# A change to a kernel

A Trainium2 kernel in raw Bass. Each change is traced through the code before it is run; then its result is given, and at the end why.

## The inputs

From the reference program:

~~~python
D_MODEL = 1024
BATCH = 1
SEQ = 256
DEPTH = 2
GRID_W = 64
CTX_LEN = 256
N_MIXERS = 4
N_MOD = 9
BLOCK_Q = 128
ROPE_BASE = 10000.0
EPS = 1e-6
NEG_INF = -1e30
D_FF = 2816
GQA_HEADS = 16
GQA_KV_HEADS = 4
GQA_HEAD_DIM = 64
GQA_WINDOW = 128
DIFF_HEADS = 8
DIFF_HEAD_DIM = 64
HGRN_HEADS = 8
HGRN_KEY_DIM = 128
HGRN_VAL_DIM = D_MODEL // HGRN_HEADS
HGRN_CHUNK = 64
MLA_HEADS = 16
MLA_Q_LORA = 256
MLA_KV_LORA = 256
MLA_NOPE = 64
MLA_ROPE = 32
MLA_V_DIM = 64
RET_HEADS = 4
RET_DK = 128
RET_DV = 128
RET_CHUNK = 128
RET_THETA = 10000.0
DIL_HEADS = 8
DIL_DH = 64
DIL_PATTERNS = ((128, 1), (512, 4), (2048, 16))
DIL_BLOCK = 128
ROPE_THETA = 500000.0
ROT_DIM = DIL_DH // 4
GLA_HEADS = 4
GLA_DK = (D_MODEL // 2) // GLA_HEADS
GLA_DV = D_MODEL // GLA_HEADS
GLA_LOWRANK = 16
GLA_TAU = 16.0
GLA_CHUNK = 64
FFN_HIDDEN = 2816
EVEN_IN = sum(EVEN_SIZES)
EVEN_MIX = RET_HEADS * RET_DV + DIL_HEADS * DIL_DH
GLA_IN = sum(GLA_SIZES)
GLA_MIX = GLA_HEADS * GLA_DV
def setup_inputs(seed=0):
    out = dict(first_inputs(seed))
    for name, value in second_inputs(seed + 1).items():
        if name != "x":
            out[name + "_2"] = value
    return out
def setup_inputs(seed=0):
    import zlib
    import numpy as np
    out = dict(_drawn_inputs(seed))
    spreads = {}
    factors = {'gqa_sinks': 8.0, 'diff_subln_w': 2.794, 'gla_b_a_2': 2.782}
    for name, (base, spread) in spreads.items():
        noise = np.random.default_rng([zlib.crc32(name.encode()), seed]).standard_normal(out[name].shape)
        drawn = base * np.exp(spread * noise) if base else spread * noise
        out[name] = jnp.asarray(drawn.astype(out[name].dtype))
    for name, factor in factors.items():
        out[name] = (out[name] * factor).astype(out[name].dtype)
    return out
~~~

## The kernel

This version passes the check below. Parts that the changes do not touch are left out, as marked.

~~~python
import math
from contextlib import ExitStack
import numpy as np
import concourse.bass as bass
from concourse import mybir
F32 = mybir.dt.float32
F32R = mybir.dt.float32r
U32 = mybir.dt.uint32
ACTF = mybir.ActivationFunctionType
ALU = mybir.AluOpType
AX = mybir.AxisListType
P = 128
S = 256
D = 1024
DT = D // P
# ... lines 16 to 21 left out
H_GQA, KV_GQA, HD = 16, 4, 64
# ... lines 23 to 25 left out
H_GLA, GLA_DV, GLA_C, GLA_R = 4, 256, 64, 16
# ... lines 27 to 37 left out
def rope_angles(kind):
    pos = np.arange(S, dtype=np.float32)
    if kind == "axial":
# ... lines 41 to 43 left out
        return np.tile(ang, (1, 2)).T
# ... lines 45 to 50 left out
    one = np.concatenate([ang, ang, np.zeros((S, 48), np.float32)], -1)
    return np.tile(one, (1, 2)).T
def constants():
    c = {}
    i, j = np.arange(S)[:, None], np.arange(S)[None, :]
    for kind in ("axial", "ret", "dil"):
        ang = rope_angles(kind).astype(np.float32)
        c[f"{kind}_cos"], c[f"{kind}_sin"] = np.cos(ang), np.sin(ang)
    c["axial_rot"] = rope_rotation(64, 16, 64)
    c["ret_rot"] = rope_rotation(128, 64, 128)
    c["dil_rot"] = rope_rotation(16, 8, 64)
    swap = np.zeros((P, P), np.float32)
    swap[np.arange(P), (np.arange(P) + 64) % P] = 1.0
# ... lines 64 to 71 stand in the diff
        count += (dist >= 0) & (dist <= window) & (dist % dil == 0)
    c["dil_mask"] = np.where(count > 0, np.log(np.maximum(count, 1)) * 8.0, NEG).reshape(2, P, S).transpose(1, 0, 2)
    decay = np.zeros((P, H_RET, 384))
    for h in range(H_RET):
        log_g = np.log(1.0 - 2.0 ** (-5.0 - h))
        m = np.where(dist >= 0, np.exp(log_g * np.maximum(dist, 0)), 0.0).T * 128 ** -0.5
# ... lines 78 to 80 left out
    a, b = np.arange(P)[:, None], np.arange(P)[None, :]
    inside = (a // GLA_C == b // GLA_C) & (a <= b)
    c["gla_sum"] = inside / 16.0
    c["gla_mask"] = np.tile(inside, (1, 2)).astype(np.uint32)
    return {k: np.ascontiguousarray(v.astype(v.dtype if v.dtype == np.uint32 else np.float32)) for k, v in c.items()}
COLS = {"norm_w": 48, "final_norm_w": 8, "ada_b": 144, "pre2": 16, "mix2": 16, "post2": 16, "final2": 8,
        "subln": 1, "sinks": 16}
COL_AT = dict(zip(COLS, np.cumsum([0] + list(COLS.values()))[:-1].tolist()))
N_COLS = sum(COLS.values())
class Gemm:
    def __init__(self, kind, iters, k, t, src, rhs=None, ready=None, dst=None, gate=None, hid0=0, i0=0, ada=None):
        self.kind, self.iters, self.k, self.t, self.src, self.rhs, self.ready = kind, iters, k, t, src, rhs, ready
# ... lines 93 to 102 left out
def build(nc, A):
    ctx = ExitStack()
    with ctx:
        def sem(name):
            return ctx.enter_context(nc.semaphore(name))
        def sb(name, shape, dt=F32, stack=ctx):
            return stack.enter_context(nc.sbuf_tensor(name, shape, dt))
        xT = sb("xT", [P, DT, 2 * S])
        XH = sb("XH", [P, DT, 2 * S], F32R)
        XL = sb("XL", [P, DT, 2 * S], F32R)
# ... lines 113 to 119 left out
        cols = sb("cols", [P, N_COLS])
# ... lines 121 to 125 left out
        ident = sb("ident", [P, P])
# ... lines 127 to 135 left out
        def arena(*specs):
            stack = ExitStack()
            got = [sb(n, s, d, stack) for n, s, d in specs]
            stack.close()
            return got
        HH, HL = arena(("HH", [P, FT, 2 * S], F32R), ("HL", [P, FT, 2 * S], F32R))
# ... lines 142 to 151 stand in the diff
            ("d_zero", [P, 1], F32), *rope_t("d"), *att_tiles("d"))
        (r_proj, r_vn, r_o, l_o, r_rt, r_mask, r_dmask, r_sm, r_cos, r_sin, r_rot, l_cos, l_sin, l_rot, *l_att) = arena(
            ("r_proj", [P, 28, S], F32), ("r_vn", [P, 2, 1024], F32), ("r_o", [P, 4, S], F32), ("l_o", [P, 2, 512], F32),
            ("r_rt", [P, 2, S], F32), ("r_mask", [P, 4, 384], F32), ("r_dmask", [P, 2, S], F32),
            ("r_sm", [P, 2, 384], F32), *rope_t("r"), *rope_t("l"), *att_tiles("l"))
        (a_proj, a_vn, a_kn, a_o, a_la, a_zm, a_b, a_el, a_st, a_sm, a_sum, a_mask, a_low, a_w2, a_ba,
         a_wr, a_wh, a_wl) = arena(
            ("a_proj", [P, 24, S], F32), ("a_vn", [P, 2, 1024], F32), ("a_kn", [P, 2, 512], F32),
            ("a_o", [P, 8, S], F32), ("a_la", [P, 2, 512], F32), ("a_zm", [P, 2, 512], F32),
            ("a_b", [P, 4, S], F32), ("a_el", [P, 4, S], F32),
            ("a_st", [P, 2, 3, S], F32), ("a_sm", [P, 2, S], F32), ("a_sum", [P, P], F32), ("a_mask", [P, S], U32),
            ("a_low", [GLA_R, S], F32), ("a_w2", [GLA_R, 512], F32), ("a_ba", [1, 512], F32),
# ... lines 164 to 170 stand in the diff
        ada_rows = sem("ada_rows")
        ada_turned = sem("ada_turned")
        ada_out = sem("ada_out")
        c_high, c_low = sem("c_high"), sem("c_low")
# ... lines 175 to 180 left out
        act_bank = sem("act_bank")
        dve_bank = sem("dve_bank")
# ... lines 183 to 193 left out
        tables = sem("tables")
# ... lines 195 to 201 left out
        def add(g):
# ... lines 203 to 235 left out
        def ffn(n, t, gate, wg, wu, wd, ada=((KH, None),)):
            wg, wu, wd = rows(wg), rows(wu), rows(wd)
            ready, hid0, i0 = (lambda k: (n_low, n["h0"] + k + 1)), state["hid"], 0
            for iters, tile in ada:
                def src(i, kind, b, i0=i0, tile=tile):
# ... lines 241 to 251 left out
        def proj(n, w, iters, t, dst, col0=0):
# ... lines 253 to 261 left out
        mix_out = [sem(f"mix_out{m}") for m in range(4)]
# ... lines 263 to 277 left out
        last = (2 * ADA_TILES - A2) // 4
# ... lines 279 to 306 left out
            return (*after, j + 4 - g.n) if after else None
        following = {id(g): nxt for g, nxt in zip(gemms, gemms[1:] + [None])}
        def res_tile(g, i, b):
            return i * 2 + b // 2 if g.k == KH else i * 4 + b
# ... lines 311 to 329 stand in the diff
                for t in range(2):
                    jobs.append(dict(
                        maps=[(d_q[64 * m:64 * m + 64, h, t * P:(t + 1) * P], d_kv[64 * m:64 * m + 64, h, :]) for m in range(2)],
                        nk=512, mask=d_zero[:, :].to_broadcast([P, 512]), head=None, v=[d_vn[:, j, h * P:(h + 1) * P] for j in range(4)],
                        o=h, t=t, c0=h * P, width=P, last=False))
            return jobs
        def dil_jobs():
            jobs = []
            for h in range(H_DIL):
                qb = 64 * (h % 2)
                for t in range(2):
                    jobs.append(dict(
                        maps=[(r_proj[qb:qb + 64, 16 + h // 2, t * P:(t + 1) * P], r_proj[qb:qb + 64, 20 + h // 2, :])],
                        nk=256, mask=r_dmask[:, t, :], head=None,
# ... lines 344 to 346 left out
        class Att:
            def __init__(self, name, jobs, tiles, cols_o, onat, sink=False, x0=0, out=None, squares=None):
                self.jobs, (self.s, self.p, self.pt, self.small) = jobs, tiles
                self.cols, self.sink, self.onat, self.x0, self.squares = cols_o, sink, onat, x0, squares
                self.scores = sem(f"{name}_scores")
                self.max = sem(f"{name}_max")
                self.exp = sem(f"{name}_exp")
                self.norm = sem(f"{name}_norm")
                self.turned = sem(f"{name}_turned")
                self.pt_ready = sem(f"{name}_pt_ready")
                self.o_done = sem(f"{name}_o_done")
                self.o_read = sem(f"{name}_o_read")
                self.o_turned = sem(f"{name}_o_turned")
                self.o_high = sem(f"{name}_o_high")
                self.o_free = out
# ... lines 362 to 374 stand in the diff
        rope_tmp = {0: g_rt, 1: d_rt, 2: r_rt}
        rot_done = [sem(f"rot_done{m}") for m in range(3)]
        rot_read = [sem(f"rot_read{m}") for m in range(3)]
        roped = [sem(f"roped{m}") for m in range(3)]
        v_turned = [sem(f"v_turned{m}") for m in range(4)]
        v_stored = [sem(f"v_stored{m}") for m in range(4)]
        kswap = sem("kswap")
        kswap_stored = sem("kswap_stored")
        def v_groups(m):
# ... lines 384 to 390 stand in the diff
            if m == 2:
                for t in range(2):
                    for tile0, c0 in ((8, 0), (24, 512)):
                        out.append(([r_proj[:, tile0 + i, t * P:(t + 1) * P] for i in range(4)],
                                    r_vn[:, t, c0:c0 + 512].rearrange("p (g n) -> p g n", g=4)))
            if m == 3:
                for t in range(2):
                    for c0 in (0, 4):
                        out.append(([a_proj[:, 8 + c0 + i, t * P:(t + 1) * P] for i in range(4)],
                                    a_vn[:, t, c0 * P:c0 * P + 512].rearrange("p (g n) -> p g n", g=4)))
# ... lines 401 to 423 left out
        last_proj = {}
        seen = None
        for kind, what in steps:
# ... lines 427 to 430 left out
        consts = {0: [(g_cos, "axial_cos"), (g_sin, "axial_sin"), (g_rot, "axial_rot"), (g_swap, "swap"), (g_mask, "gqa_mask")],
# ... lines 432 to 435 left out
        tables_at = {}
# ... lines 437 to 443 left out
        def _(sp):
            for g in gemms:
                def load(i):
                    for j, (kind, b) in enumerate(g.order):
                        if g.p0 > 0 or not isinstance(i, int):
                            sp.wait_ge(split_done, i * g.n + (g.p0 + j - 3))
                        sp.dma_start(raw[:, j % 4, 0:g.k, :] if kind == "w" else wide(raw, j % 4), g.src(i, kind, b)).then_inc(raw_ready[j % 4], 16)
# ... lines 451 to 454 left out
        def _(pool):
            pool.dma_start(cols[:, :], A["cols"]).then_inc(in_loaded, 16)
            pool.dma_start(csil[:, :, :], A["c_cols"]).then_inc(in_loaded, 16)
            pool.dma_start(ident[:, :], A["ident"]).then_inc(in_loaded, 16)
            pool.dma_start(xT[:, :, :], A["xT"].rearrange("(k p) n -> p k n", p=P)).then_inc(x_loaded, 16)
            def load_tables(m):
                pool.wait_ge(arena_free, turn_before_mix[m])
                for dst, name in consts[m]:
                    if name is None:
                        pool.wait_ge(gs["zero"], 1)
                        pool.dma_start(a_wr[:, :, 0:GLA_R], rows(A["gla_w_in_2"][0])[:, :, 3072:3072 + GLA_R]).then_inc(tables, 16)
                    else:
# ... lines 467 to 475 stand in the diff
            pe.wait_ge(setup_done, 1)
            pe.wait_ge(c_high, 1)
            pe.wait_ge(c_low, 1)
            pe.wait_ge(fold_ready, 1)
# ... lines 480 to 495 left out
            def piece(g, i, j, b, first):
# ... lines 497 to 504 left out
                else:
                    out = bank[b]
                    pe.wait_ge(dve_bank if a else act_bank, 2 * (g.e0 + i) + (1 + b // 2))
# ... lines 508 to 540 left out
            def rotate(m):
                for n, (src, tile, rot, _, _) in enumerate(ropes[m]):
                    if n >= 4:
                        pe.wait_ge(rot_read[m], n - 3)
                    nc.tensor.matmul(bank[n % 4][:, 0:S], rot[:, :], src[:, tile, 0:S], start=True,
                                     stop=True).then_inc(rot_done[m], 1)
# ... lines 547 to 553 left out
            def attention(a):
                jobs, n = a.jobs, len(a.jobs)
                for s in range(n + 5):
                    if s < n:
                        j = jobs[s]
                        if s >= 2:
                            pe.wait_ge(a.max, len(j["maps"]) * (s - 1))
                        for m, (q, k) in enumerate(j["maps"]):
                            nc.tensor.matmul(bank[2 * (s % 2) + m][:, 0:j["nk"]], q, k, start=True,
                                             stop=True).then_inc(a.scores, 1)
                    if 2 <= s < n + 2:
                        j = jobs[s - 2]
                        two = len(j["maps"]) == 2
                        pe.wait_ge(a.norm if two else a.exp, s - 1)
                        if s >= 4:
                            pe.wait_ge(a.pt_ready, s - 3)
                        probs = a.p[:, s % 2, :] if two else a.logits(s - 2)
                        for c in range(j["nk"] // P):
                            last = nc.tensor.transpose(bank[4 + s % 2][:, c * P:(c + 1) * P], probs[:, c * P:(c + 1) * P], ident[:, :])
                        last.then_inc(a.turned, 1)
                    if 3 <= s < n + 3:
                        j = jobs[s - 3]
                        pe.wait_ge(a.pt_ready, s - 2)
                        if s >= 5:
                            pe.wait_ge(a.o_read, s - 4)
                        nk = j["nk"] // P
                        for c in range(nk):
                            last = nc.tensor.matmul(bank[6 + (s - 3) % 2][:, 0:j["width"]], a.pt[:, (s - 3) % 2, c * P:(c + 1) * P],
                                                    j["v"][c], start=(c == 0), stop=(c == nk - 1))
                        last.then_inc(a.o_done, 1)
                    if s >= 5 and jobs[s - 5]["last"]:
                        o = jobs[s - 5]["o"]
                        pe.wait_ge(a.o_read, s - 4)
                        if o >= 2:
                            pe.wait_ge(a.o_free, o - 1)
                        for t in range(a.cols // P):
                            last = nc.tensor.transpose(bank[1 + 2 * (o % 2)][:, t * P:(t + 1) * P],
                                                       a.onat[:, t, o * P:(o + 1) * P], ident[:, :])
                        last.then_inc(a.o_turned, 1)
                if a.squares is None:
                    pe.wait_ge(a.o_free, jobs[-1]["o"] + 1)
            def head_norm(h):
                w = S if h.joined else 2 * S
                def stat(c, src, b, done):
# ... lines 598 to 600 left out
                    else:
                        last = nc.tensor.matmul(bank[b][:, 0:w], ones_e[:, :], src, start=True, stop=True)
                    last.then_inc(done, 1)
                for step in range(h.chunks + 1):
# ... lines 605 to 608 left out
                    if step == 0:
                        continue
                    c = step - 1
                    pe.wait_ge(h.squared, c + 1)
# ... lines 613 to 630 stand in the diff
                pe.wait_ge(lam_prod, 1)
                nc.tensor.matmul(bank[4][:, 0:2], ones_1[0:64, :], d_lw[0:64, 8:10], start=True, stop=True).then_inc(lam_sum, 1)
                rotate(1)
                turn_v(1)
                pe.wait_ge(v_stored[1], 8)
                pe.wait_ge(lam_exp, 1)
                pe.wait_ge(roped[1], len(ropes[1]))
                attention(dif)
                for h in range(H_DIFF):
                    pe.wait_ge(dif_scaled, 1 + h // 4)
                    for t in range(2):
                        c0 = (h % 2) * S + t * P
# ... lines 643 to 645 left out
            def mix2():
                pe.wait_ge(tables, tables_at[2])
# ... lines 648 to 651 left out
                pe.wait_ge(roped[2], len(ropes[2]))
# ... lines 653 to 669 left out
            def mix3():
# ... lines 671 to 684 left out
                for h in range(H_GLA):
                    for t in range(2):
                        c0 = (h % 2) * S + t * P
# ... lines 688 to 697 left out
                for h in range(H_GLA):
# ... lines 699 to 718 left out
                    for e in range(2):
# ... lines 720 to 723 left out
                        for n in range(1, 4):
                            c0 = e * 256 + n * 64
# ... lines 726 to 739 left out
        def _(act):
            count = [0]
            def link(ins):
                count[0] += 1
                ins.then_inc(act_self, 1)
                act.wait_ge(act_self, count[0])
# ... lines 746 to 822 left out
            def attention(a):
                jobs, n = a.jobs, len(a.jobs)
                for s in range(n + 6):
                    if 2 <= s < n + 2:
                        nk = jobs[s - 2]["nk"]
                        act.wait_ge(a.turned, s - 1)
                        nc.scalar.activation(a.pt[:, s % 2, 0:nk], bank[4 + s % 2][:, 0:nk], ACTF.Copy).then_inc(a.pt_ready, 1)
                    if s < n:
                        nm, sm = len(jobs[s]["maps"]), a.small[:, s, :]
                        act.wait_ge(a.max, nm * s + nm)
                        for m in range(nm):
                            last = nc.scalar.activation(a.logits(s, m), a.logits(s, m), ACTF.Exp, bias=sm[:, m:m + 1],
                                                        scale=HD ** -0.5, accum_out=sm[:, 2 + m:3 + m])
                        if a.sink:
                            c = COL_AT["sinks"] + jobs[s]["head"]
                            last = nc.scalar.activation(sm[:, 4:5], cols[:, c:c + 1], ACTF.Exp, bias=sm[:, 0:1])
                        last.then_inc(a.exp, 1)
                    if a.squares is not None and 5 <= s < n + 5:
                        j = jobs[s - 5]
                        act.wait_ge(a.o_read, s - 4)
                        if s >= 13:
                            act.wait_ge(a.squared, s - 12)
                        i = s - 5
                        nc.scalar.activation(sq[:, (i // 4) % 2, (i % 4) * P:(i % 4 + 1) * P], a.onat[:, j["t"], j["c0"]:j["c0"] + P],
                                             ACTF.Square, accum_out=a.squares[:, j["t"] * 8 + j["o"]:j["t"] * 8 + j["o"] + 1]).then_inc(a.squared, 1)
                    if a.squares is None and s >= 6 and jobs[s - 6]["last"]:
                        o = jobs[s - 6]["o"]
                        act.wait_ge(a.o_turned, o + 1)
                        nc.scalar.activation(XH[:, a.x0 + o, 0:a.cols], bank[1 + 2 * (o % 2)][:, 0:a.cols], ACTF.Copy).then_inc(a.o_high, 1)
            def head_norm(h):
                def squares(c):
# ... lines 854 to 856 left out
                    nc.scalar.activation(sq[:, c % 2, :].rearrange("p (e n) -> p e n", e=2), h.data[:, 2 * c:2 * c + 2, :],
                                         ACTF.Square).then_inc(h.squared, 1)
                    src, t0 = h.gate
                    if c >= 2:
                        act.wait_ge(h.gated, c - 1)
                    nc.scalar.activation(sg[:, c % 2, :].rearrange("p (e n) -> p e n", e=2),
                                         src[:, t0 + 2 * c:t0 + 2 * c + 2, :], ACTF.Silu).then_inc(h.sig, 1)
                squares(0)
                for c in range(h.chunks):
# ... lines 866 to 869 left out
                    nc.scalar.activation(tn[:, c % 2, 0:w], bank[2 + c % 2][:, 0:w], ACTF.Sqrt, bias=eps[:, 0:1]).then_inc(h.root, 1)
                    act.wait_ge(h.gated, c + 1)
                    nc.scalar.activation(XH[:, h.x0 + 2 * c:h.x0 + 2 * c + 2, 0:S], h.data[:, 2 * c:2 * c + 2, :],
                                         ACTF.Copy).then_inc(h.high, 1)
            def mix0():
                act.wait_ge(act_bank, 2 * (last_proj[0].e0 + last_proj[0].iters) + 2)
                store_v(0)
# ... lines 877 to 883 stand in the diff
                store_v(1)
                attention(dif)
                act.wait_ge(dif.squared, len(dif.jobs))
                nc.scalar.activation(d_ss[:, :], d_ss[:, :], ACTF.Sqrt, scale=1.0 / P, bias=eps[:, 0:1]).then_inc(dif_root, 1)
                for i in range(4):
                    act.wait_ge(dif_turned, i + 1)
                    nc.scalar.activation(XH[:, 2 * i:2 * i + 2, 0:S], bank[i][:, :].rearrange("p (e n) -> p e n", e=2), ACTF.Copy,
                                         scale=d_lw[:, 0:1]).then_inc(dif_high, 1)
            def mix2():
                store_v(2)
                for h in range(H_RET):
                    act.wait_ge(ret_o, h + 1)
                    nc.scalar.activation(r_o[:, h, :], bank[2 + h % 2][:, 0:256], ACTF.Copy).then_inc(mix_in[2], 1)
                head_norm(hn[2])
                attention(dil)
            def mix3():
                act.wait_ge(gs["low"], 1)
                nc.scalar.activation(a_low[:, :], bank[4][0:GLA_R, 0:S], ACTF.Copy).then_inc(gs["lowc"], 1)
# ... lines 902 to 904 left out
                nc.scalar.activation(a_la[:, :, :], a_la[:, :, :], ACTF.Ln, bias=ones_1[:, 0:1]).then_inc(gs["ln"], 1)
                act.wait_ge(gs["bs"], 1)
                nc.scalar.activation(a_eb[:, :, :], a_b[:, :, :], ACTF.Exp).then_inc(gs["eb"], 1)
                act.wait_ge(gs["bd"], 1)
                nc.scalar.activation(a_en[:, :, :], a_b[:, :, :], ACTF.Exp, scale=-1.0).then_inc(gs["eb"], 1)
                nc.scalar.activation(a_el[:, :, :], a_el[:, :, :], ACTF.Exp).then_inc(gs["el"], 1)
                for t in range(2):
                    act.wait_ge(gs["kturn"], t + 1)
                    nc.scalar.activation(a_kn[:, t, :], bank[6 + t][:, :], ACTF.Copy).then_inc(gs["kstore"], 1)
                for h in range(H_GLA):
                    act.wait_ge(gs["o"], h + 1)
                    nc.scalar.activation(a_o[:, 2 * h:2 * h + 2, :], bank[6 + h % 2][:, :].rearrange("p (e n) -> p e n", e=2),
                                         ACTF.Copy).then_inc(mix_in[3], 1)
# ... lines 918 to 935 left out
        def _(dve):
            count = [0]
            def link(ins):
                count[0] += 1
                ins.then_inc(dve_self, 1)
                dve.wait_ge(dve_self, count[0])
# ... lines 942 to 961 left out
            def ada_store(g, i):
                tile = i * 4 + g.ada
                dve.wait_ge(ada_turned, i + (g.a0 + 1))
                bias = cols[:, bass.ds(tile + ab, 4)].rearrange("p (n o) -> p n o", o=1).to_broadcast([P, 4, 2])
# ... lines 966 to 987 left out
            def body(g, i, after):
                q, t = i * g.n + g.p0, g.t
                down = g.k == KH
                for j, (kind, b) in enumerate(g.order):
# ... lines 992 to 997 left out
                    if g.kind == "up":
                        half = b // 2
# ... lines 1000 to 1008 left out
                    if g.kind == "res" and (b % 2 or not down):
                        dve.wait_ge(piece_done, q + (j + 1))
                        d = res_tile(g, i, b)
                        src = bank[4 + (b // 2 if down else b % 2)]
# ... lines 1013 to 1072 left out
            def rotate(m):
                tmp = rope_tmp[m]
                dve.wait_ge(tables, tables_at[m])
                for n, (src, tile, _, cos, sin) in enumerate(ropes[m]):
                    dve.wait_ge(rot_done[m], n + 1)
                    x = src[:, tile, 0:S]
                    if n >= 2:
                        dve.wait_ge(roped[m], n - 1)
                    nc.vector.tensor_tensor(tmp[:, n % 2, :], bank[n % 4][:, 0:S], sin[:, :], ALU.mult).then_inc(rot_read[m], 1)
                    link(nc.vector.tensor_tensor(x, x, cos[:, :], ALU.mult))
                    nc.vector.tensor_tensor(x, x, tmp[:, n % 2, :], ALU.add).then_inc(roped[m], 1)
            def attention(a):
                jobs, n = a.jobs, len(a.jobs)
                for s in range(n + 7):
                    if 1 <= s <= n:
                        nm, sm, nk = len(jobs[s - 1]["maps"]), a.small[:, s - 1, :], jobs[s - 1]["nk"]
# ... lines 1089 to 1100 left out
                    if 4 <= s < n + 4:
# ... lines 1102 to 1104 left out
                        nc.vector.tensor_scalar(a.onat[:, j["t"], j["c0"]:j["c0"] + j["width"]], bank[6 + (s - 4) % 2][:, 0:j["width"]],
                                                sm[:, 6:7], None, ALU.mult).then_inc(a.o_read, 1)
                    if s < n:
                        j = jobs[s]
                        nm, sm, nk = len(j["maps"]), a.small[:, s, :], j["nk"]
                        if nm == 2 and s >= 2:
                            dve.wait_ge(a.norm, s - 1)
                        if nm == 1 and s >= 4:
                            dve.wait_ge(a.turned, s - 3)
                        for m in range(nm):
                            dve.wait_ge(a.scores, nm * s + m + 1)
# ... lines 1116 to 1118 left out
                            if a.sink:
                                nc.vector.tensor_scalar(sm[:, 0:1], sm[:, 6:7], -HD ** -0.5, g_nsink[:, j["head"]:j["head"] + 1],
                                                        ALU.mult, ALU.min).then_inc(a.max, 1)
                            else:
                                nc.vector.tensor_scalar(sm[:, m:m + 1], sm[:, 6 + m:7 + m], -HD ** -0.5, None, ALU.mult).then_inc(a.max, 1)
                    if a.squares is None and s >= 7 and jobs[s - 7]["last"]:
                        o = jobs[s - 7]["o"]
                        dve.wait_ge(a.o_high, o + 1)
                        nc.vector.tensor_tensor(XL[:, a.x0 + o, 0:a.cols], bank[1 + 2 * (o % 2)][:, 0:a.cols],
                                                XH[:, a.x0 + o, 0:a.cols].bitcast(F32), ALU.subtract).then_inc(a.o_free, 1)
            def head_norm(h):
                def centre(c):
                    d = h.data[:, 2 * c:2 * c + 2, :]
                    dve.wait_ge(h.mean, c + 1)
                    nc.vector.tensor_tensor(d, d, stat_of(h, bank[c % 2][:, :]), ALU.subtract).then_inc(h.centred, 1)
                centre(0)
                for c in range(h.chunks):
# ... lines 1136 to 1140 left out
                    link(nc.vector.tensor_tensor(d, d, sg[:, c % 2, :].rearrange("p (e n) -> p e n", e=2), ALU.mult))
                    dve.wait_ge(h.root, c + 1)
                    link(nc.vector.reciprocal(r, r))
                    nc.vector.tensor_tensor(d, d, stat_of(h, tn[:, c % 2, :]), ALU.mult).then_inc(h.gated, 1)
# ... lines 1145 to 1155 stand in the diff
                nc.vector.tensor_tensor(d_lw[0:64, 8:10], lp[:, :, 0], lp[:, :, 1], ALU.mult).then_inc(lam_prod, 1)
                c = COL_AT["subln"]
                nc.vector.tensor_scalar(d_lw[:, 0:1], cols[:, c:c + 1], 1.0 - LAMBDA_INIT, None, ALU.mult)
                link(nc.vector.memset(d_zero[:, :], 0.0))
                dve.wait_ge(lam_exp, 1)
                link(nc.vector.tensor_tensor(d_lw[:, 13:14], d_lw[:, 11:12], d_lw[:, 10:11], ALU.subtract))
                link(nc.vector.tensor_scalar(d_lw[:, 14:15], d_lw[:, 13:14], -LAMBDA_INIT, None, ALU.add))
                rotate(1)
                attention(dif)
                dve.wait_ge(dif_root, 1)
                link(nc.vector.reciprocal(d_ss[:, :], d_ss[:, :]))
                for half in range(2):
                    o = d_o[:, :, half * 512:half * 512 + 512].rearrange("p t (h n) -> p t h n", h=4)
                    inv = d_ss[:, :].rearrange("p (t h o) -> p t h o", t=2, o=1)[:, :, 4 * half:4 * half + 4, :]
                    nc.vector.tensor_tensor(o, o, inv.to_broadcast([P, 2, 4, P]), ALU.mult).then_inc(dif_scaled, 1)
                for i in range(4):
                    dve.wait_ge(dif_high, i + 1)
                    nc.vector.scalar_tensor_tensor(
                        out=XL[:, 2 * i:2 * i + 2, 0:S], in0=bank[i][:, :].rearrange("p (e n) -> p e n", e=2), scalar=d_lw[:, 0:1],
                        in1=XH[:, 2 * i:2 * i + 2, 0:S].bitcast(F32), op0=ALU.mult, op1=ALU.subtract).then_inc(mix_out[1], 2)
            def mix2():
                rotate(2)
                for h in range(H_RET):
# ... lines 1179 to 1181 left out
                    nc.vector.tensor_tensor(r_sm[:, h % 2, :], bank[h % 2][:, 0:384], r_mask[:, h, :], ALU.mult).then_inc(ret_masked, 1)
                head_norm(hn[2])
                attention(dil)
            def mix3():
                dve.wait_ge(tables, tables_at[3])
                link(nc.vector.tensor_copy(a_wh[:, :, :], a_wr[:, :, :]))
                nc.vector.tensor_tensor(a_wl[:, :, :], a_wr[:, :, :], a_wh[:, :, :].bitcast(F32), ALU.subtract).then_inc(gs["wsplit"], 1)
# ... lines 1189 to 1213 left out
                for h in range(H_GLA):
# ... lines 1215 to 1218 left out
                    for n in range(3):
# ... lines 1220 to 1222 left out
                        else:
                            dve.wait_ge(gs["st"], 3 * h + n)
                            c0 = n * GLA_C + GLA_C - 1
# ... lines 1226 to 1270 left out
~~~

## The check

Each version is built for the chip and then run in the instruction-level simulator with its race detector on. The run must end, and the outputs must be finite and agree with the reference within bounds. A version can fail by a data race, a semaphore race, a deadlock, NaN or inf, wrong values, a read of memory that it has not written, or a refusal by the build. The simulator fills memory that was never written with NaN and refuses most reads of bytes that still belong to an earlier tile. The race detector takes semaphore waits and drains, with what follows from them, as order. Queue order serves between TensorE's matmuls and transposes, except in the row-tile case below; on another engine it does not order a compute instruction's write after an earlier compute instruction's read, whatever the distance. It also counts as data races, when nothing orders them, two engines on one PSUM bank and 32-partition quadrant, reads included; two matmuls from different row tiles of one tiling mode into one bank and quadrant; and two Pool instructions in which different Q7 cores both read or both write the same 16 partitions, the cores being counted from each operand's start partition. A wait on an engine's compute instruction covers its earlier compute instructions. Most reads of SBUF or PSUM bytes last written under another tensor's name are refused, padding included.

## Change 1, to the kernel above

~~~diff
--- before.py
+++ after.py
@@ -64,8 +64,7 @@
     c["swap"] = swap
     c["ident"] = np.eye(P, dtype=np.float32)
     band = np.where(np.abs(i - j) <= 128, 0.0, NEG)
-    full = np.concatenate([band, np.zeros((S, S))], 1)
-    c["gqa_mask"] = full.reshape(2, P, 2 * S).transpose(1, 0, 2)
+    c["gqa_mask"] = np.stack([band[0:P, P:S], band[P:S, 0:P]], 1)
     dist = i - j
     count = np.zeros((S, S))
     for window, dil in ((128, 1), (512, 4), (2048, 16)):
@@ -142,10 +141,14 @@
         att_tiles = lambda n: [(f"{n}_s", [P, 4, 512], F32), (f"{n}_p", [P, 2, 512], F32),
                                (f"{n}_pt", [P, 2, 512], F32), (f"{n}_small", [P, 64, 8], F32)]
         rope_t = lambda n: [(f"{n}_cos", [P, S], F32), (f"{n}_sin", [P, S], F32), (f"{n}_rot", [P, P], F32)]
-        (g_proj, g_ks, g_vn, g_o, g_mask, g_swap, g_rt, g_nsink, g_cos, g_sin, g_rot, *g_att) = arena(
-            ("g_proj", [P, 12, 2 * S], F32), ("g_ks", [P, 2, 2 * S], F32), ("g_vn", [P, 4, 256], F32),
-            ("g_o", [P, 4, 1024], F32), ("g_mask", [P, 2, 512], F32), ("g_swap", [P, P], F32), ("g_rt", [P, 2, S], F32),
-            ("g_nsink", [P, 16], F32), *rope_t("g"), *att_tiles("g"))
+        (g_proj, g_ks, g_vn, g_o, g_mask, g_maskr, g_identr, g_swap, g_rt, g_rc, g_nsink, g_cos, g_sin, g_rot, g_p, g_pt,
+         g_max, g_nm, g_es, g_den) = arena(
+            ("g_proj", [P, 12, 2 * S], F32), ("g_ks", [P, 2, 2 * S], F32), ("g_vn", [P, 4, KV_GQA, HD + 2], F32),
+            ("g_o", [P, 4, 1024], F32), ("g_mask", [P, 2, P], F32), ("g_maskr", [P, 2, P], F32R), ("g_identr", [P, P], F32R),
+            ("g_swap", [P, P], F32), ("g_rt", [P, 2, 2 * S], F32), ("g_rc", [P, 2, 2 * S], F32),
+            ("g_nsink", [P, 16], F32), *rope_t("g"),
+            ("g_p", [P, 2, 2, 512], F32), ("g_pt", [P, 2, 2, 512], F32), ("g_max", [P, 2, 4], F32),
+            ("g_nm", [P, 2, 4], F32), ("g_es", [P, 24, 4], F32), ("g_den", [P, 2, 4], F32))
         (d_q, d_kv, d_vn, d_o, d_ss, d_rt, d_lam, d_lw, d_zero, d_cos, d_sin, d_rot, *d_att) = arena(
             ("d_q", [P, 8, S], F32), ("d_kv", [P, 16, 2 * S], F32), ("d_vn", [P, 4, 1024], F32),
             ("d_o", [P, 2, 1024], F32), ("d_ss", [P, 16], F32), ("d_rt", [P, 2, S], F32), ("d_lam", [64, 4], F32), ("d_lw", [P, 16], F32),
@@ -164,7 +167,8 @@
             ("a_wr", [P, DT, P], F32), ("a_wh", [P, DT, P], F32R), ("a_wl", [P, DT, P], F32R))
         a_eb = a_zm[:, :, :].rearrange("p a (h n) -> p (a h) n", h=2)
         a_en = a_b
-        bank = [ctx.enter_context(nc.psum_tensor(f"bank{i}", [P, 512], F32)) for i in range(8)]
+        psum = ctx.enter_context(nc.psum_tensor("bank", [P, 8, 512], F32))
+        bank = [psum[:, i, :] for i in range(8)]
         in_loaded = sem("in_loaded")
         x_loaded = sem("x_loaded")
         raw_ready = [sem(f"raw_ready{b}") for b in range(4)]
@@ -311,19 +315,24 @@
         def x_ready(n, k):
             g = n["last"]
             return g.r0 + k + 3
-        def gqa_jobs():
-            jobs = []
-            for h in range(H_GQA):
-                kv, qb = h // 4, 64 * (h % 2)
-                ksrc = g_proj[:, 8 + kv // 2, :] if 64 * (kv % 2) == qb else g_ks[:, kv // 2, :]
-                for t in range(4):
-                    keys = (0, 512) if t < 2 else (256, 512)
-                    jobs.append(dict(
-                        maps=[(g_proj[qb:qb + 64, h // 2, t * P:(t + 1) * P], ksrc[qb:qb + 64, keys[0]:keys[1]])],
-                        nk=keys[1] - keys[0], mask=g_mask[:, t, :] if t < 2 else g_mask[:, 0, 256:512], head=h,
-                        v=[g_vn[:, keys[0] // P + j, kv * 64:kv * 64 + 64] for j in range((keys[1] - keys[0]) // P)],
-                        o=h // 2, t=t, c0=h * 64, width=64, last=(h % 2 == 1 and t == 3)))
-            return jobs
+        G_JOBS = [(p, t) for p in range(H_GQA // 2) for t in range(3)]
+        def gqa_q(p, m, t):
+            return g_proj[64 * m:64 * m + 64, p, t * P:(t + 1) * P]
+        def gqa_k(p, m):
+            kv = p // 2
+            return (g_proj[:, 8 + kv // 2, :] if kv % 2 == m else g_ks[:, kv // 2, :])[64 * m:64 * m + 64, :]
+        def gqa_logits(s):
+            b = 2 * (s % 2)
+            if G_JOBS[s][1] == 2:
+                return psum[:, b:b + 2, :].rearrange("p m (t n) -> p m t n", t=2)
+            return psum[:, b:b + 2, :].rearrange("p m (t n) -> p m t n", t=1)
+        def gqa_small(tile, s):
+            return tile[:, s % 2, 0:4] if G_JOBS[s][1] == 2 else tile[:, s % 2, 0:2]
+        def gqa_out(s):
+            n = 4 if G_JOBS[s][1] == 2 else 2
+            return bank[6 + s % 2][:, 0:n * (HD + 2)].rearrange("p (j d) -> p j d", d=HD + 2)
+        g_sem = {n: sem("gqa_" + n) for n in ("consts", "vones", "roped_cos", "scores", "nm", "es_in", "exp", "es", "turned", "pt",
+                                              "o_done", "o_read", "x_turned", "x_high")}
         def diff_jobs():
             jobs = []
             for h in range(H_DIFF):
@@ -362,13 +371,12 @@
                 self.squared = sem(f"{name}_squared")
             def logits(self, s, m=0):
                 return self.s[:, (2 * (s % 2) + m) if len(self.jobs[s]["maps"]) == 2 else s % 4, 0:self.jobs[s]["nk"]]
-        gqa = Att("gqa", gqa_jobs(), g_att, 512, g_o, sink=True, out=mix_out[0])
         dif = Att("dif", diff_jobs(), d_att, 256, d_o, squares=d_ss)
         dil = Att("dil", dil_jobs(), l_att, 256, l_o, x0=4, out=dil_out)
         dif_root, dif_scaled = sem("subln_root"), sem("subln_scaled")
         dif_turned, dif_high = sem("subln_turned"), sem("subln_high")
         ropes = {
-            0: [(g_proj, n, g_rot, g_cos, g_sin) for n in (8, 9, 0, 1, 2, 3, 4, 5, 6, 7)],
+            0: [(g_proj, n, g_rot, g_cos, g_sin) for n in (8, 0, 2, 4, 6)],
             1: [(d_kv, n, d_rot, d_cos, d_sin) for n in range(8)] + [(d_q, n, d_rot, d_cos, d_sin) for n in range(8)],
             2: [(r_proj, n, r_rot, r_cos, r_sin) for n in range(8)] + [(r_proj, n, l_rot, l_cos, l_sin) for n in range(16, 24)],
         }
@@ -384,7 +392,7 @@
             out = []
             if m == 0:
                 for i in range(2):
-                    out.append(([g_proj[:, 10 + i, t * P:(t + 1) * P] for t in range(4)], g_vn[:, :, i * P:(i + 1) * P]))
+                    out.append(([g_proj[:, 10 + i, t * P:(t + 1) * P] for t in range(4)], g_vn[:, :, 2 * i:2 * i + 2, 0:HD]))
             if m == 1:
                 for i in range(8):
                     out.append(([d_kv[:, 8 + i, t * P:(t + 1) * P] for t in range(4)], d_vn[:, :, i * P:(i + 1) * P]))
@@ -467,9 +475,21 @@
                         src = A[name]
                         d = dst[tuple([slice(None)] * len(dst.shape))]
                         pool.dma_start(d, src).then_inc(tables, 16)
+            def gqa_cos():
+                pool.wait_ge(tables, tables_at[0])
+                pool.wait_ge(act_bank, 2 * (last_proj[0].e0 + last_proj[0].iters) + 2)
+                pool.wait_ge(dve_bank, 2 * (last_proj[0].e0 + last_proj[0].iters) + 2)
+                for n, (src, tile, _, cos, _) in enumerate(ropes[0]):
+                    if n >= 2:
+                        pool.wait_ge(roped[0], n - 1)
+                    nc.gpsimd.tensor_tensor(g_rc[:, n % 2, :].rearrange("p (e n) -> p e n", e=2), src[:, tile:tile + 2, 0:S],
+                                            cos[:, :].rearrange("p (o n) -> p o n", o=1).to_broadcast([P, 2, S]),
+                                            ALU.mult).then_inc(g_sem["roped_cos"], 1)
             for kind, what in steps:
                 if kind == "mix_start":
                     load_tables(what)
+                if kind == "mix" and what == 0:
+                    gqa_cos()
             pool.wait_ge(tables, tables_at[3])
         @block.tensor
         def _(pe):
@@ -613,18 +633,82 @@
                     if c >= 2:
                         pe.wait_ge(h.gated, c - 1)
                     stat(c, sq[:, c % 2, :].rearrange("p (e n) -> p e n", e=2), 2 + c % 2, h.var)
+            def gqa_scores(s):
+                p, t = G_JOBS[s]
+                if s >= 2:
+                    pe.wait_ge(g_sem["exp"], s - 1)
+                for m in range(2):
+                    b = bank[2 * (s % 2) + m]
+                    if t < 2:
+                        last = nc.tensor.matmul(b, gqa_q(p, m, t), gqa_k(p, m), start=True, stop=False)
+                    else:
+                        for c in range(2):
+                            last = nc.tensor.matmul(b[:, c * S:(c + 1) * S], gqa_q(p, m, 2 + c), gqa_k(p, m)[:, S:2 * S],
+                                                    start=True, stop=True)
+                if t < 2:
+                    for m in range(2):
+                        c0 = P if t == 0 else 0
+                        last = nc.tensor.matmul(bank[2 * (s % 2) + m][:, c0:c0 + P], g_identr[:, :], g_maskr[:, t, :],
+                                                start=False, stop=True)
+                last.then_inc(g_sem["scores"], 1)
+            def gqa_turn(s):
+                pe.wait_ge(g_sem["exp"], s + 1)
+                if s >= 1:
+                    pe.wait_ge(g_sem["pt"], s)
+                if s >= 3 and s % 3 == 0:
+                    pe.wait_ge(mix_out[0], s // 3)
+                for m in range(2):
+                    for c in range(4):
+                        last = nc.tensor.transpose(bank[4 + m][:, c * P:(c + 1) * P], g_p[:, s % 2, m, c * P:(c + 1) * P], ident[:, :])
+                last.then_inc(g_sem["turned"], 1)
+            def gqa_values(s):
+                p, t = G_JOBS[s]
+                pe.wait_ge(g_sem["pt"], s + 1)
+                if s >= 2:
+                    pe.wait_ge(g_sem["o_read"], s - 1)
+                o = gqa_out(s)
+                for m in range(2):
+                    for half in range(2 if t == 2 else 1):
+                        n = 2 if t == 2 else 4
+                        for c in range(n):
+                            last = nc.tensor.matmul(o[:, m * (2 if t == 2 else 1) + half, :],
+                                                    g_pt[:, s % 2, m, (half * 2 + c) * P:(half * 2 + c + 1) * P],
+                                                    g_vn[:, 2 + c if t == 2 else c, p // 2, :], start=(c == 0), stop=(c == n - 1))
+                last.then_inc(g_sem["o_done"], 1)
+            def gqa_pair_out(p):
+                pe.wait_ge(g_sem["o_read"], 3 * p + 3)
+                pe.wait_ge(g_sem["pt"], 3 * p + 3)
+                for t in range(4):
+                    last = nc.tensor.transpose(bank[4][:, t * P:(t + 1) * P], g_o[:, t, p * P:(p + 1) * P], ident[:, :])
+                last.then_inc(g_sem["x_turned"], 1)
             def mix0():
                 pe.wait_ge(tables, tables_at[0])
                 banks_free(last_proj[0])
-                rotate(0)
+                for n, (src, tile, rot, _, _) in enumerate(ropes[0]):
+                    if n >= 4:
+                        pe.wait_ge(rot_read[0], n - 3)
+                    nc.tensor.matmul(bank[n % 4].rearrange("p (e n) -> p e n", e=2), rot[:, :], src[:, tile:tile + 2, 0:S], start=True,
+                                     stop=True).then_inc(rot_done[0], 1)
                 turn_v(0)
                 for i in range(2):
-                    pe.wait_ge(roped[0], i + 1)
+                    pe.wait_ge(roped[0], 1)
                     nc.tensor.matmul(bank[4 + i][:, :], g_swap[:, :], g_proj[:, 8 + i, :], start=True, stop=True).then_inc(kswap, 1)
                 pe.wait_ge(kswap_stored, 2)
                 pe.wait_ge(v_stored[0], 2)
+                pe.wait_ge(g_sem["consts"], 3)
                 pe.wait_ge(roped[0], len(ropes[0]))
-                attention(gqa)
+                n = len(G_JOBS)
+                for s in range(n + 4):
+                    if s < n:
+                        gqa_scores(s)
+                    if s >= 5 and (s - 5) % 3 == 2:
+                        gqa_pair_out((s - 5) // 3)
+                    if 2 <= s < n + 2:
+                        gqa_turn(s - 2)
+                    if 3 <= s < n + 3:
+                        gqa_values(s - 3)
+                gqa_pair_out(H_GQA // 2 - 1)
+                pe.wait_ge(mix_out[0], H_GQA // 2)
             def mix1():
                 pe.wait_ge(tables, tables_at[1])
                 banks_free(last_proj[1])
@@ -877,7 +961,35 @@
                 for i in range(2):
                     act.wait_ge(kswap, i + 1)
                     nc.scalar.activation(g_ks[:, i, :], bank[4 + i][:, :], ACTF.Copy).then_inc(kswap_stored, 1)
-                attention(gqa)
+                n = len(G_JOBS)
+                for s in range(n + 6):
+                    if 2 <= s < n + 2:
+                        act.wait_ge(g_sem["turned"], s - 1)
+                        if s >= 4:
+                            act.wait_ge(g_sem["o_done"], s - 3)
+                        nc.scalar.activation(g_pt[:, s % 2, :, :], psum[:, 4:6, :], ACTF.Copy).then_inc(g_sem["pt"], 1)
+                    if s < n:
+                        logits, nm = gqa_logits(s), gqa_small(g_nm, s)
+                        parts = 2 if G_JOBS[s][1] == 2 else 1
+                        p = g_p[:, s % 2, :, :].rearrange("p m (t n) -> p m t n", t=parts)
+                        act.wait_ge(g_sem["nm"], s + 1)
+                        if s >= 2:
+                            act.wait_ge(g_sem["turned"], s - 1)
+                        for m in range(2):
+                            for c in range(parts):
+                                i = m * parts + c
+                                last = nc.scalar.activation(p[:, m, c, :], logits[:, m, c, :], ACTF.Exp, bias=nm[:, i:i + 1],
+                                                            scale=HD ** -0.5)
+                        last.then_inc(g_sem["exp"], 1)
+                        act.wait_ge(g_sem["es_in"], s + 1)
+                        es = g_es[:, s, 0:2 * parts]
+                        nc.scalar.activation(es, es, ACTF.Exp).then_inc(g_sem["es"], 1)
+                    if s >= 5 and (s - 5) % 3 == 2:
+                        pair_high((s - 5) // 3)
+                pair_high(H_GQA // 2 - 1)
+            def pair_high(p):
+                act.wait_ge(g_sem["x_turned"], p + 1)
+                nc.scalar.activation(XH[:, p, :], bank[4][:, :], ACTF.Copy).then_inc(g_sem["x_high"], 1)
             def mix1():
                 act.wait_ge(lam_sum, 1)
                 nc.scalar.activation(d_lw[:, 10:12], bank[4][:, 0:2], ACTF.Exp).then_inc(lam_exp, 1)
@@ -1145,11 +1257,71 @@
                     dve.wait_ge(h.high, c + 1)
                     nc.vector.tensor_tensor(XL[:, h.x0 + 2 * c:h.x0 + 2 * c + 2, 0:S], d,
                                             XH[:, h.x0 + 2 * c:h.x0 + 2 * c + 2, 0:S].bitcast(F32), ALU.subtract).then_inc(h.out, 2)
+            def gqa_max(s):
+                p, t = G_JOBS[s]
+                n = 2 if t == 2 else 1
+                logits, mx, nm = gqa_logits(s), gqa_small(g_max, s), gqa_small(g_nm, s)
+                c = COL_AT["sinks"] + 2 * p
+                nsink = g_nsink[:, 2 * p:2 * p + 2].rearrange("p (h o) -> p h o", o=1).to_broadcast([P, 2, n])
+                sink = cols[:, c:c + 2].rearrange("p (h o) -> p h o", o=1).to_broadcast([P, 2, n])
+                dve.wait_ge(g_sem["scores"], s + 1)
+                if s >= 2:
+                    dve.wait_ge(g_sem["exp"], s - 1)
+                link(nc.vector.tensor_reduce(mx.rearrange("p (m t) -> p m t", m=2), logits, AX.X, ALU.max))
+                nc.vector.scalar_tensor_tensor(out=nm.rearrange("p (m t) -> p m t", m=2), in0=mx.rearrange("p (m t) -> p m t", m=2),
+                                               scalar=-HD ** -0.5, in1=nsink, op0=ALU.mult, op1=ALU.min).then_inc(g_sem["nm"], 1)
+                dve.wait_ge(g_sem["nm"], s + 1)
+                nc.vector.tensor_tensor(g_es[:, s, 0:2 * n].rearrange("p (m t) -> p m t", m=2), nm.rearrange("p (m t) -> p m t", m=2),
+                                        sink, ALU.add).then_inc(g_sem["es_in"], 1)
+            def gqa_normal(s):
+                p, t = G_JOBS[s]
+                n = 4 if t == 2 else 2
+                o, den, es = gqa_out(s), gqa_small(g_den, s), g_es[:, s, 0:n]
+                dve.wait_ge(g_sem["o_done"], s + 1)
+                dve.wait_ge(g_sem["es"], s + 1)
+                link(nc.vector.tensor_tensor(den, o[:, :, HD:HD + 1].rearrange("p j o -> p (j o)"), es, ALU.add))
+                link(nc.vector.reciprocal(den, den))
+                if t == 2:
+                    for m in range(2):
+                        last = nc.vector.tensor_tensor(
+                            g_o[:, 2:4, (2 * p + m) * HD:(2 * p + m + 1) * HD], o[:, 2 * m:2 * m + 2, 0:HD],
+                            den[:, 2 * m:2 * m + 2].rearrange("p (j o) -> p j o", o=1).to_broadcast([P, 2, HD]), ALU.mult)
+                else:
+                    last = nc.vector.tensor_tensor(
+                        g_o[:, t, 2 * p * HD:(2 * p + 2) * HD].rearrange("p (j d) -> p j d", d=HD), o[:, :, 0:HD],
+                        den.rearrange("p (j o) -> p j o", o=1).to_broadcast([P, 2, HD]), ALU.mult)
+                last.then_inc(g_sem["o_read"], 1)
+            def gqa_pair_low(p):
+                dve.wait_ge(g_sem["x_high"], p + 1)
+                nc.vector.tensor_tensor(XL[:, p, :], bank[4][:, :], XH[:, p, :].bitcast(F32), ALU.subtract).then_inc(mix_out[0], 1)
             def mix0():
+                dve.wait_ge(tables, tables_at[0])
+                nc.vector.memset(g_vn[:, :, :, HD:HD + 2], 1.0).then_inc(g_sem["consts"], 1)
+                nc.vector.tensor_copy(g_maskr[:, :, :], g_mask[:, :, :]).then_inc(g_sem["consts"], 1)
+                nc.vector.tensor_copy(g_identr[:, :], ident[:, :]).then_inc(g_sem["consts"], 1)
                 c = COL_AT["sinks"]
-                rotate(0)
                 link(nc.vector.tensor_scalar(g_nsink[:, :], cols[:, c:c + 16], -1.0, None, ALU.mult))
-                attention(gqa)
+                for n, (src, tile, _, _, sin) in enumerate(ropes[0]):
+                    dve.wait_ge(rot_done[0], n + 1)
+                    if n >= 2:
+                        dve.wait_ge(roped[0], n - 1)
+                    rt = g_rt[:, n % 2, :].rearrange("p (e n) -> p e n", e=2)
+                    nc.vector.tensor_tensor(rt, bank[n % 4].rearrange("p (e n) -> p e n", e=2),
+                                            sin[:, :].rearrange("p (o n) -> p o n", o=1).to_broadcast([P, 2, S]),
+                                            ALU.mult).then_inc(rot_read[0], 1)
+                    dve.wait_ge(rot_read[0], n + 1)
+                    dve.wait_ge(g_sem["roped_cos"], n + 1)
+                    nc.vector.tensor_tensor(src[:, tile:tile + 2, 0:S], rt, g_rc[:, n % 2, :].rearrange("p (e n) -> p e n", e=2),
+                                            ALU.add).then_inc(roped[0], 1)
+                n = len(G_JOBS)
+                for s in range(n + 7):
+                    if s < n:
+                        gqa_max(s)
+                    if 4 <= s < n + 4:
+                        gqa_normal(s - 4)
+                    if s >= 6 and (s - 6) % 3 == 2:
+                        gqa_pair_low((s - 6) // 3)
+                gqa_pair_low(H_GQA // 2 - 1)
             def mix1():
                 dve.wait_ge(tables, tables_at[1])
                 lp = d_lam[:, :].rearrange("p (a b) -> p a b", b=2)
~~~

### Trace

1. The diff, hunk by hunk.
 - Constants: `gqa_mask` becomes [128, 2, 128], the two off-diagonal band blocks.
 - Arena g: `g_vn` becomes [P,4,4,66]; new `g_maskr`, `g_identr`, `g_rc`, `g_p`, `g_pt`, `g_max`, `g_nm`, `g_es`, `g_den`; `g_att` goes.
 - PSUM: eight tensors become one `psum`, with `bank[i]` as views.
 - Jobs: `gqa_jobs` becomes `G_JOBS`, 8 pairs × 3 = 24 jobs, with the `g_sem` semaphores.
 - `Att("gqa")` goes; `ropes[0]` has five double-tile entries.
 - `v_groups(0)` targets `g_vn[:, :, 2i:2i+2, 0:HD]`.
 - Pool: `gqa_cos`, run at step ("mix", 0).
 - PE, ACT and DVE: new mix0 pipelines on banks 0-3 (scores), 4-5 (probability turns and pair output) and 6-7 (values).

2. Masks. Query tile 0 needs the band against keys 128..255, tile 1 against keys 0..127. `c0 = P if t == 0 else 0` puts `band[0:P, P:S]` and `band[P:S, 0:P]` there. The identity product is `ident.T @ mask`, so rows stay queries. The DMA target [P,2,P] matches the stacked source. This closes.

3. Arena space. New g sum: 24576+4096+4224+16384+1024+1024+512+512+4096+4096+64+2560+8192+8192+32+32+384+32 = 80032 bytes. The d arena is 8192+32768+16384+8192+64+2048+16+64+4+2560+18432 = 88724, already larger. No growth of the peak.

4. PSUM views. `bank[b]` with further slices or `rearrange` is ordinary access-pattern slicing. ACT's `psum[:, 4:6, :]` reads two whole banks in one instruction, which is in bounds.

5. `store_v(0)`. The destination is now [P,4,2,64] where the other groups are three-dimensional with 4 × 128 elements. The copying line lies in left-out code, so whether its source shape fits cannot be settled here. It stays an open risk of refusal.

6. Rope. PE rotates tiles (8,9), (0,1), (2,3), (4,5), (6,7), 512 columns each, into banks 0,1,2,3,0. Entry 4 waits `rot_read[0]` ≥ 1, which frees bank 0. Pool multiplies cos into `g_rc[n%2]`; at n=2 it waits `roped[0]` ≥ 1, the add that read slot 0. DVE waits `rot_done` n+1 and `roped_cos` n+1 before overwriting the source tile, so both readers are done. `kswap` now waits `roped[0]` ≥ 1, which covers tiles 8 and 9 together. Pool operands are SBUF only and start at partition 0. Whether steps holds ("mix", 0) is in left-out lines.

7. Score matmuls. For map m the contraction rows are 64m..64m+63 and the bank is 2(s%2)+m, so one bank always meets the same 64-row tile. The mask product uses the full array, another tiling mode. `start=True` over 512 columns sets the bits and `start=False` then adds on 128 columns, as the Trainium skill's PSUM page describes for flag 0. For t=2, two starts in one bank clear bits only, and the first half accumulates no more. Closed.

8. Score bank reuse. `gqa_scores(s)` waits `exp` ≥ s-1, that is job s-2; that exp waited on `nm`, which follows DVE's linked reduce. Both readers are covered. `g_nm[s%2]` is rewritten after `exp` ≥ s-1, and DVE's own es_in read of job s-2 is behind the linked reduce of job s-1. Closed.

9. Values. Heads 2p and 2p+1 both use kv = p//2. With t=2, key tiles 2+c pair with pt columns (half·2+c)·128. Outputs are 2 or 4 groups of 66, at most 264 columns. The ones columns are memset before `consts` reaches 3. `gqa_values(s)` waits `pt` ≥ s+1 and `o_read` ≥ s-1. Closed.

10. The PE loop by hand, `for s in range(n + 4)` with n=24:
 - s=0: scores(0). s=1: scores(1).
 - s=2: scores(2) after exp ≥ 1; turn(0) after exp ≥ 1.
 - s=3: scores(3), turn(1) after pt ≥ 1, values(0).
 - s=4: scores(4), turn(2) after pt ≥ 2, values(1).
 - s=5: scores(5); `(s - 5) % 3` is 0, so no pair output; then `gqa_turn(3)`.

 Can turn(3) start? It contains `if s >= 3 and s % 3 == 0: pe.wait_ge(mix_out[0], s // 3)`, with its own s=3. It needs `mix_out[0]` ≥ 1.

11. Who raises `mix_out[0]`? `gqa_pair_low(p)` on DVE is the printed writer, `.then_inc(mix_out[0], 1)`, after `g_sem["x_high"]` ≥ p+1. ACT's `pair_high(p)` raises x_high after `g_sem["x_turned"]` ≥ p+1. x_turned is raised only by PE's `gqa_pair_out(p)`. On PE that runs where `s >= 5 and (s - 5) % 3 == 2`, first at s=7 with p=0.

 PE is one instruction stream, and its s=7 work comes after the s=5 wait. So PE waits at s=5 for a semaphore whose first increment depends on PE's own s=7 transposes. The old gqa attention, the other writer through `a.o_free`, is no longer called. The cycle is closed.

12. Could another engine break it? ACT reaches pt(2) and exp(4); at its s=5 it waits `turned` ≥ 4, which turn(3) never gives. Its s=5 exp follows that wait, so even exp(5) does not run. DVE completes max(5) and needs `o_done` for job 2, whose values(2) stand behind turn(3). Nothing reaches pair 0's output, and job 2's `o_read` (3) is itself a prerequisite of `gqa_pair_out(0)`. All three engines stop.

13. A second fault behind it: `gqa_pair_out(0)` at s=7 waits only `pt` ≥ 3, while turn(4) at s=6 has just filled bank 4, which ACT's copy of job 4 (pt ≥ 5) must still read. That would be a PE write against an ACT read of bank 4, but the run stops before PE issues it.

14. Other early items: DVE's normalisation waits `o_done` and `es`; g_p reuse waits `turned` ≥ s-1; g_pt reuse waits `o_done` ≥ s-3. These hold for the jobs that run.

15. Weighing. The turn(3) wait is certain on every schedule and comes at the fourth job. The bank 4 race is later and unreached. The `store_v` shape stays unseen and could refuse the build first. The forecast is a hang in mix0.

Verdict before the run: it deadlocks (chance of passing: 3 in 100).

### Result

The version deadlocked.

~~~text
DeadlockException: Deadlock detected!
simulate(): machine quiescent with 21 timeline(s) still parked — deadlock:
  Core 0: PE waits for DVE, DVE waits for PE.
  The program has branches, so an instruction said to be still to come may never run.
  Core 0: PE is stuck at I-2463 (Matmult, kernel.py:662): mix_out0 (Sem133) is 0 and must be >= 1. DVE I-14053 (TensorTensor, kernel.py:1296) would add 1, but comes 25 instructions after I-14010, where DVE is stuck; 8 more instructions would add to it.
  Core 0: DVE is stuck at I-14010 (EventSemaphore, just before kernel.py:1270): gqa_s
~~~

## Trying a fix

Steps 10 and 11 found it: PE's I-2463 is `gqa_turn(3)` with `mix_out0` (Sem133) at 0, needing 1 from DVE's I-14053 in `gqa_pair_low`. Eight further increments make nine for eight pairs: `gqa_pair_low(7)` runs twice, and so does `pair_high(7)`. DVE's line is cut at `gqa_s`.

~~~diff
--- before.py
+++ after.py
@@ -656,6 +656,6 @@
                 if s >= 1:
                     pe.wait_ge(g_sem["pt"], s)
-                if s >= 3 and s % 3 == 0:
-                    pe.wait_ge(mix_out[0], s // 3)
+                if s >= 5 and s % 3 == 2:
+                    pe.wait_ge(mix_out[0], (s - 2) // 3)
                 for m in range(2):
                     for c in range(4):
@@ -678,5 +678,5 @@
             def gqa_pair_out(p):
                 pe.wait_ge(g_sem["o_read"], 3 * p + 3)
-                pe.wait_ge(g_sem["pt"], 3 * p + 3)
+                pe.wait_ge(g_sem["pt"], min(3 * p + 5, len(G_JOBS)))
                 for t in range(4):
                     last = nc.tensor.transpose(bank[4][:, t * P:(t + 1) * P], g_o[:, t, p * P:(p + 1) * P], ident[:, :])
@@ -964,4 +964,6 @@
                 n = len(G_JOBS)
                 for s in range(n + 6):
+                    if s >= 5 and (s - 5) % 3 == 2:
+                        pair_high((s - 5) // 3)
                     if 2 <= s < n + 2:
                         act.wait_ge(g_sem["turned"], s - 1)
@@ -985,7 +987,4 @@
                         es = g_es[:, s, 0:2 * parts]
                         nc.scalar.activation(es, es, ACTF.Exp).then_inc(g_sem["es"], 1)
-                    if s >= 5 and (s - 5) % 3 == 2:
-                        pair_high((s - 5) // 3)
-                pair_high(H_GQA // 2 - 1)
             def pair_high(p):
                 act.wait_ge(g_sem["x_turned"], p + 1)
@@ -1320,7 +1319,6 @@
                     if 4 <= s < n + 4:
                         gqa_normal(s - 4)
-                    if s >= 6 and (s - 6) % 3 == 2:
-                        gqa_pair_low((s - 6) // 3)
-                gqa_pair_low(H_GQA // 2 - 1)
+                    if s >= 5 and (s - 5) % 3 == 2:
+                        gqa_pair_low((s - 5) // 3)
             def mix1():
                 dve.wait_ge(tables, tables_at[1])
~~~

At s=7 `gqa_pair_out(0)` waits `pt` ≥ 5, then `gqa_turn(5)` waits `mix_out[0]` ≥ 1. ACT now copies the pair before job 5's turn, and DVE subtracts it before `gqa_max(8)`, so neither waits on the blocked PE. Pair 7 falls at s=28 in both loops, once each. The bank 4 race of step 13 closes too. Left-out lines and races that the hang hid remain the risk; a pass is more likely than not. Chance of passing: 77 in 100.

The patched version passed the check.

The pass confirms that the hang is gone and that nothing it hid fails the check; the patched version was not run on a chip. The patch cures the fault. The wait on `pt` and the removed repeats of pair 7 had no run of their own, so neither is proven alone.

## Why change 1 failed

A wait can be met only if no link in its producer chain lies later on the waiting engine's own stream. That rule comes from the code and the message. Before the change, `attention` put its `a.o_free` wait right before an output's transposes, for an output already issued, and used banks 1 and 3, apart from the turns' banks 4 and 5.

A chip would likely hang too (not run): these are ordinary semaphore waits, and the Trainium skill's page on debugging hangs lists an unsatisfiable set of waits as a cause.

The trace in hindsight. The verdict before the run was right, by the right cause. Steps 10 and 11 decided it.

Step 12 is false in "needs `o_done` for job 2": in trip 6 `gqa_max(6)` comes first, so DVE stops at `scores` ≥ 7.

Step 13's race is real in the code, but no run reached it. The patched version lacks it: `min(3 * p + 5, len(G_JOBS))` gives 5 for pair 0.

The trace missed the duplicated last pair: ACT reaches pair 7 at s=28 and DVE at s=29, then both repeat it after the loop. The patched version drops both calls after the loops.

Step 5 (`store_v`) and step 6 (`steps`) rested on left-out lines; the build and the pass settle both.

To carry over. When a software pipeline hands a shared PSUM bank or another buffer between two uses, write each engine's trips in order and check that every part of a wait's producer chain that lies on the waiting engine's own stream comes before the wait, and that the wait comes no later than the first reuse after the hand-over.
